# A change to a kernel

A Trainium2 kernel in raw Bass. Each change is traced through the code before it is run; then its result is given, and at the end why.

## The inputs

From the reference program:

~~~python
D_MODEL = 1024
BATCH = 1
SEQ = 256
DEPTH = 2
DEC_BATCH = 8
DEC_SEQ = 4
PAST_LEN = 2048
PAGE_SIZE = 128
N_MIXERS = 2
N_CONV_LAYERS = (DEPTH + N_MIXERS - 1) // N_MIXERS
N_RET_LAYERS = DEPTH // N_MIXERS
CONV_DIM = D_MODEL
CONV_WIDTH = 3
RET_HEADS = 4
RET_DK = D_MODEL // RET_HEADS
RET_DV = 2 * RET_DK
RET_CHUNK = 128
ROPE_BASE = 10000.0
N_MEM = 256
XA_HEADS = 4
XA_DIM = D_MODEL // XA_HEADS
XA_WIDTH = XA_HEADS * XA_DIM
N_GROUPS = 4
EXPERTS_PER_GROUP = 8
N_EXPERTS = N_GROUPS * EXPERTS_PER_GROUP
TOP_K_IN_GROUP = 2
EXPERT_FF = 256
EPS = 1e-6
CONV_MIX_W = 3 * CONV_DIM
CONV_IN = CONV_MIX_W + XA_WIDTH
CONV_OUT_IN = CONV_DIM + XA_WIDTH
RET_MIX_W = 2 * RET_HEADS * RET_DK + 2 * RET_HEADS * RET_DV
RET_IN = RET_MIX_W + XA_WIDTH
RET_OUT_IN = RET_HEADS * RET_DV + XA_WIDTH
kernel_name = 'hybrid_conv_retention_hmoe_step'
_drawn_inputs = setup_inputs
def setup_inputs(seed: int = 0) -> dict:
    key = jax.random.key(seed)
    ks = jax.random.split(key, 24)
    f32 = jnp.float32
    def nrm(k, shape, scale):
        return jax.random.normal(k, shape, f32) * scale
    return {
        'x_prompt': nrm(ks[0], (BATCH, SEQ, D_MODEL), 1.0),
        'x_sample': nrm(ks[1], (DEC_BATCH, DEC_SEQ, D_MODEL), 1.0),
        'state_conv': nrm(ks[2], (N_CONV_LAYERS, DEC_BATCH, CONV_WIDTH - 1, CONV_DIM), 1.0),
        'state_ret': nrm(ks[3], (N_RET_LAYERS, DEC_BATCH, RET_HEADS, RET_DK, RET_DV), 0.25),
        'cache_mem_k': nrm(ks[4], (DEPTH, DEC_BATCH, N_MEM, XA_HEADS, XA_DIM), 1.0),
        'cache_mem_v': nrm(ks[5], (DEPTH, DEC_BATCH, N_MEM, XA_HEADS, XA_DIM), 1.0),
        'mem_prompt': nrm(ks[6], (BATCH, N_MEM, D_MODEL), 1.0),
        'norm_mix': 1.0 + nrm(ks[7], (DEPTH, D_MODEL), 0.02),
        'norm_ffn': 1.0 + nrm(ks[8], (DEPTH, D_MODEL), 0.02),
        'mem_norm': 1.0 + nrm(ks[9], (DEPTH, D_MODEL), 0.02),
        'w_mem_kv': nrm(ks[10], (DEPTH, D_MODEL, 2 * XA_WIDTH), D_MODEL ** -0.5),
        'conv_w_in': nrm(ks[11], (N_CONV_LAYERS, D_MODEL, CONV_IN), D_MODEL ** -0.5),
        'conv_w': nrm(ks[12], (N_CONV_LAYERS, CONV_WIDTH, CONV_DIM), CONV_WIDTH ** -0.5),
        'conv_w_out': nrm(ks[13], (N_CONV_LAYERS, CONV_OUT_IN, D_MODEL), CONV_OUT_IN ** -0.5),
        'ret_w_in': nrm(ks[14], (N_RET_LAYERS, D_MODEL, RET_IN), D_MODEL ** -0.5),
        'ret_gn': 1.0 + nrm(ks[15], (N_RET_LAYERS, RET_HEADS * RET_DV), 0.02),
        'ret_w_out': nrm(ks[16], (N_RET_LAYERS, RET_OUT_IN, D_MODEL), RET_OUT_IN ** -0.5),
        'moe_w_group': nrm(ks[17], (DEPTH, D_MODEL, N_GROUPS), D_MODEL ** -0.5),
        'moe_w_router': nrm(ks[18], (DEPTH, D_MODEL, N_EXPERTS), D_MODEL ** -0.5),
        'moe_w_gate_up': nrm(ks[19], (DEPTH, N_EXPERTS, D_MODEL, 2 * EXPERT_FF), D_MODEL ** -0.5),
        'moe_w_down': nrm(ks[20], (DEPTH, N_EXPERTS, EXPERT_FF, D_MODEL), EXPERT_FF ** -0.5),
        'final_norm': 1.0 + nrm(ks[21], (D_MODEL,), 0.02),
    }
def setup_inputs(seed=0):
    import zlib
    import numpy as np
    out = dict(_drawn_inputs(seed))
    spreads = {}
    factors = {'mem_norm': 2.768, 'ret_gn': 3.099, 'final_norm': 2.752}
    for name, (base, spread) in spreads.items():
        noise = np.random.default_rng([zlib.crc32(name.encode()), seed]).standard_normal(out[name].shape)
        drawn = base * np.exp(spread * noise) if base else spread * noise
        out[name] = __import__('jax').numpy.asarray(drawn.astype(out[name].dtype))
    for name, factor in factors.items():
        out[name] = (out[name] * factor).astype(out[name].dtype)
    return out
~~~

## The kernel

This version passes the check below. Parts that the changes do not touch are left out, as marked.

~~~python
from contextlib import ExitStack
import numpy as np
import concourse.bass as bass
from concourse import mybir
F32 = mybir.dt.float32
I32 = mybir.dt.int32
U32 = mybir.dt.uint32
ALU = mybir.AluOpType
ACT = mybir.ActivationFunctionType
AX = mybir.AxisListType
P = 128
D = 1024
KD = D // P
# ... lines 14 to 24 left out
SLOT = 4096
R = 7
SPILL = 6
FILL = 1
CAP = 32
# ... lines 30 to 39 stand in the diff
BLK = [(0, 128), (128, 128), (256, 32)]
LOGG = [float(np.log1p(-np.exp2(-5.0 - h))) for h in range(H)]
SEQ_A = ([("kv0", c) for c in range(4)] + [("cin", c) for c in range(8)] + [("kc0", c) for c in range(4)]
# ... lines 43 to 72 left out
SPLIT = ("gu", (1, 2, 0))
# ... lines 74 to 79 left out
YSUMS, YOUTS = 2 * PACKS + 1, PACKS + 1
def constant_columns():
    cols = [("ident", P), ("ones", P), ("tri", P), ("cos", T), ("sin", T),
# ... lines 83 to 97 left out
CC, NCC = constant_columns()
PC, NPC = parameter_columns()
def build(nc, a):
    with ExitStack() as ctx:
# ... lines 102 to 104 left out
        def S(name):
            if name not in sems:
                sems[name] = ctx.enter_context(nc.semaphore(name))
            return sems[name]
# ... lines 109 to 115 left out
        bank = [ctx.enter_context(nc.psum_tensor(f"bank{i}", [P, 512], F32)) for i in range(8)]
        def C(name, rows=P):
            o, w = CC[name]
            return cst[0:rows, o:o + w]
# ... lines 120 to 122 left out
        def ar(off, n):
            return arena[:, off:off + n]
        def v3(ap, k):
            return ap.rearrange("p (k t) -> p k t", k=k)
        def v4(ap, o, k):
            return ap.rearrange("p (o k n) -> p o k n", o=o, k=k)
        HM1, KTO, VO, SQO, CATO, PHO, QMO = 0, 2048, 4096, 6144, 8448, 15360, 18688
# ... lines 130 to 166 left out
        s1, on = v3(ar(HM1, 1024), 2), v3(ar(HM1 + 1024, 1024), 2)
        ktail, ST = v3(ar(SQO, 512), 2), ar(SQO + 512, 384)
        rot = ar(SQO + 896, 288)
        dec = CATO + 16 * T
        early = v3(ar(CATO + 2048, KD * T), KD)
# ... lines 172 to 199 left out
        router = rt(576)
        wr_sb, lpart = router[:, 0:288], router[:, 288:576]
        ms3, rstd3 = rt(3), rt(3)
# ... lines 203 to 213 stand in the diff
        act_, tg = ar(SQO + 768, FF), ar(SQO + 1024, FF)
# ... lines 215 to 221 stand in the diff
            n = AT[name]
            eng.wait_ge(S(f"landed{n % R}"), 16 * LOADS[name])
            return slot(n % R)
        def beside(name):
            half, waves = SLOT // 2, CC["cos"][0]
            return {0: (ar(CATO + 2048, half), ar(CATO + 4096, half)),
                    1: (ar(KTO, half), ar(VO, half)),
                    2: (ar(CATO + 2048, half), ar(CATO + 4096, half)),
                    3: (hT_[:, 0:half], ar(HM1, half)),
                    4: (hT_[:, 0:half], ar(VO, half)),
                    5: (ar(CATO, 1024), ar(SQO + 768, 1536), ar(QMO + 1472, 512), ar(KTO + 1024, 1024)),
                    6: (ar(CATO, 1024), ar(SQO + 768, 1536), router[:, 0:512], cst[:, waves:waves + 1024]),
                    8: (ar(KTO, SLOT),), 9: (ar(CATO + 2048, SLOT),), 10: (ar(CATO + 2048, SLOT),),
                    11: (hT_[:, 0:half], ar(VO, half))}[EXTRA[name]]
# ... lines 236 to 253 left out
        X_BANKS = (0, 1, 5, 6)
        SPREAD = ((2, 3, 4), (0, 1, 4))
        JOBS = (0, 1, None, 2, 3, 4, 5, 6, 7)
        DECODE = JOBS.index(None)
# ... lines 258 to 352 left out
        def _(sp):
            sp.dma_start(par[:, :], a["par"]).then_inc(S("par_in"), 16)
            half = SLOT // 2
# ... lines 356 to 370 left out
            def spill(L):
                sp.wait_ge(S(f"npass{L}"), 1)
                more = sp.value_load(npass[0:1, L:L + 1], min_val=0, max_val=PASSES - 1)
                with sp.If(more > 0):
                    sp.wait_ge(S("y_added"), KD * PACKS * (L + 1))
                    with sp.Fori(0, more) as p:
                        with sp.Fori(0, PACKS) as i:
                            sp.wait_ge(S(f"spill_dve{L}"), p * (STEP_DVE * PACKS) + i * STEP_DVE + SPILL_DVE["began"])
                            for j in range(SPILL):
                                src = a["gu"][bass.ds(i * 4 + (L * 4 * PACKS + j), 1)] if j < 4 else \
# ... lines 381 to 384 left out
            def load_beside(name):
# ... lines 386 to 412 left out
                src, o = source(name), 0
                for part in beside(name):
                    sp.dma_start(part, src[:, o:o + part.shape[1]]).then_inc(beside_in(name)[0], 16)
                    o += part.shape[1]
            def load_first_half():
# ... lines 418 to 421 left out
                src, o = source(SPLIT), 0
                for part in first_half():
                    sp.dma_start(part, src[:, o:o + part.shape[1]]).then_inc(S("half_home"), 16)
                    o += part.shape[1]
            for name in RING:
# ... lines 427 to 437 left out
                src = source(name)
                if n == 0:
                    sp.dma_start(slot(0)[:, half:SLOT], src[:, half:SLOT]).then_inc(S("landed0"), 16)
                elif name == SPLIT:
                    sp.dma_start(slot(n % R)[:, half:SLOT], src[:, half:SLOT]).then_inc(S(f"landed{n % R}"), 16)
                elif name in SPILL_AT:
                    sp.dma_start(slot(n % R)[:, 0:half], src[:, 0:half]).then_inc(S("last_half"), 16)
                    sp.dma_start(slot(n % R)[:, half:SLOT], src[:, half:SLOT]).then_inc(S(f"landed{n % R}"), 16)
                else:
                    sp.dma_start(slot(n % R)[:, 0:src.shape[1]], src).then_inc(S(f"landed{n % R}"), 16)
# ... lines 448 to 456 left out
        def _(pe):
# ... lines 458 to 464 left out
            def memory_kv(i, j, part=range(2)):
                c, mb = divmod(j, 2)
                src = (hm0, hm1)[i]
                if i == 0 and c == 0:
                    src = hmu
# ... lines 470 to 496 left out
            def attention(i):
                def decode_scores():
                    pe.wait_ge(S("qmask_x"), i + 1)
                    for c in range(4):
                        k2 = landed(pe, (f"kc{i}", c)).rearrange("p (b h m) -> p b h m", b=2, h=8)
                        for bi in range(2):
                            for dt in range(2):
                                for h in range(H):
                                    b = 2 * c + bi
                                    mm = pe.matmul(bank[0][32 * h:32 * h + 32, 0:NM],
                                                   qm[:, 2 * h + dt, 32 * b:32 * b + 32], k2[:, bi, 2 * h + dt, :],
                                                   start=(b == 0 and dt == 0), stop=(b == NB - 1 and dt == 1),
                                                   skip_group_check=True)
# ... lines 510 to 538 left out
                def decode_values(c):
# ... lines 540 to 542 left out
                    for bi in range(2):
                        for mb in range(2):
                            for h in range(H):
                                b = 2 * c + bi
                                mm = pe.matmul(bank[7][32 * h:32 * h + 32, 0:NM],
# ... lines 548 to 550 left out
                                               skip_group_check=True)
# ... lines 552 to 635 left out
            def partial_logits(i, k):
# ... lines 637 to 640 left out
                pe.matmul(bank[6][0:NG + NE, 0:T], wr[:, k, :], hT[:, k, :], start=(k == 0), stop=(k == KD - 2),
                          skip_group_check=True).then_inc(S("partial"), 1)
# ... lines 643 to 665 left out
            def partial_sums(i):
# ... lines 667 to 671 left out
                for b, (t0, n) in enumerate(BLK):
                    pe.matmul(bank[0][0:n, 40 * b:40 * b + E], lpart[0:E, t0:t0 + n], C("ident", E)[:, 0:E],
                              start=(b == 0), stop=False, skip_group_check=True)
            def last_sums(i):
# ... lines 676 to 678 left out
                for b, (t0, n) in enumerate(BLK):
                    mm = pe.matmul(bank[0][0:n, 40 * b:40 * b + E], hT[:, k, t0:t0 + n], wr[:, k, :],
                                   start=False, stop=True, skip_group_check=True)
# ... lines 682 to 685 left out
            def route(i):
                if i == 0:
                    memory_kv(1, 0, (0,))
                else:
                    for _ in range(FILL):
                        pe.matmul(bank[3][:, :], C("ident"), xT_[:, 0:512], start=True, stop=True)
# ... lines 692 to 694 left out
                pe.matmul(ranks[:, 0:2, :], C("tri"), M[:, 0:2, :], start=True, stop=False, skip_group_check=True)
                pe.matmul(ranks[:, 1:3, :], C("ones"), M[:, 0:1, :].to_broadcast([P, 2, NE]), start=False,
                          stop=False, skip_group_check=True)
                pe.matmul(ranks[:, 2, :], C("ones"), M[:, 1, :], start=False, stop=False, skip_group_check=True)
                for g in range(4):
                    pe.matmul(ranks[32 * g:32 * g + 32, 2, :], C("tri", TD)[:, 0:TD], M[0:TD, 2, :], start=False,
                              stop=True, skip_group_check=True)
                pe.matmul(ranks[:, 3, :], C("fold", TD), M[0:TD, 2, :], start=False, stop=True,
                          skip_group_check=True).then_inc(S("ranks"), 1)
                if i == 0:
                    memory_kv(1, 0, (1,))
                else:
                    pe.matmul(bank[3][:, :], C("ident"), xT_[:, 0:512], start=True, stop=True)
            def count_chosen():
                for bb, (t0, n) in enumerate(BLK):
# ... lines 710 to 724 stand in the diff
                if name in EXTRA:
                    pe.wait_ge(*beside_in(name))
                    return blocks(beside(name))
                if name == SPLIT:
                    pe.wait_ge(S("half_home"), 32)
                    return blocks(first_half() + (landed(pe, name)[:, SLOT // 2:SLOT],))
# ... lines 731 to 737 left out
            def gate_up_chunk(c, w, xt):
                for kk in range(2):
                    k = 2 * c + kk
                    for e in range(PK):
                        mm = pe.matmul(bank[2][32 * e:32 * e + 32, :], xt[:, k, 32 * e:32 * e + 32],
                                       w[2 * e + kk],
                                       start=(k == 0), stop=(k == KD - 1), skip_group_check=True)
                return mm
            def down_half(n, w):
                wv = blocks(w) if n == 0 else w[0].rearrange("p (s j n) -> p j s n", s=2, j=2 * PK)
                for f in range(2):
                    for e in range(PK):
                        out = bank[5 + n][32 * e:32 * e + 32, :]
                        mm = pe.matmul(out if n == 0 else v3(out, 2), actT[:, f, 32 * e:32 * e + 32],
                                       wv[2 * e + f] if n == 0 else wv[:, 2 * e + f], start=(f == 0), stop=(f == 1),
                                       skip_group_check=True)
                return mm
            def down_quarter(s, w):
                wv = w.rearrange("p (s e f n) -> p s e f n", s=2, e=PK, f=2)
                for f in range(2):
                    for e in range(PK):
                        mm = pe.matmul(bank[6 - s][32 * e:32 * e + 32, 0:256], actT[:, f, 32 * e:32 * e + 32],
                                       wv[:, s, e, f, :], start=(f == 0), stop=(f == 1), skip_group_check=True)
                return mm
            def keep_warm(n):
                for _ in range(n):
                    pe.matmul(bank[6][:, 0:3 * P], C("ident"), cst[:, 0:3 * P], start=True, stop=True,
                              skip_group_check=True)
            def turn_gates():
                for b, (t0, n) in enumerate(BLK):
                    mm = pe.transpose(bank[7][:, t0:t0 + n], gated_m[0:n, b, :], C("ident", n)[:, 0:n])
                return mm
            def turn_act():
# ... lines 771 to 797 stand in the diff
                        if o == 0:
                            pe.wait_ge(S("y_out_a"), YOUTS * L + i + 1)
                        if o == 0 and i:
# ... lines 801 to 803 left out
                        if o == 6 and i == PACKS - 1:
                            pe.wait_ge(S("y_out_a"), YOUTS * L + YOUTS)
                        if o == 1 and i != PACKS - 2:
                            pe.wait_ge(S("actT_out"), PACKS * L + min(i + 2, PACKS))
# ... lines 808 to 820 left out
                    combine(i, (6, 7))
                    if L == 1:
                        final_sums(range(4, KD), "squared", KD * NORM["final"]).then_inc(S("final_sum"), 1)
# ... lines 824 to 831 stand in the diff
                            if L == 0:
                                keep_warm(3)
                        gate_up_chunk(c, gate_up_landed(L, i, c), xgT).then_inc(S("gu_sum"), 1)
                    pe.wait_ge(S("gated"), PACKS * L + i + 1)
                    pe.wait_ge(S("gt_out"), PACKS * L + i)
                    turn_gates().then_inc(S("gt_turned"), 1)
                    if L == 1:
                        keep_warm(1)
                    pe.wait_ge(S("act_ready"), PACKS * L + i + 1)
                    turn_act().then_inc(S("act_turned"), 1)
                    if L == 1:
                        keep_warm(2)
                    pe.wait_ge(S("actT_out"), PACKS * L + i + 1)
                    down_half(0, down_landed(L, i, 0)).then_inc(S("y_sum"), 1)
# ... lines 846 to 858 stand in the diff
                        pe.wait_ge(S("y_out_d"), PACKS * L + i)
# ... lines 860 to 868 stand in the diff
                        count_chosen()
                    pick(i + 1)
# ... lines 871 to 880 left out
                    pe.wait_ge(S("gated"), PACKS * L + i + 1)
# ... lines 882 to 885 left out
                        pe.wait_ge(S("kv1_out"), 2 * MEMORY_IN[i] + 2)
                    pe.wait_ge(S("act_ready"), PACKS * L + i + 1)
# ... lines 888 to 894 stand in the diff
                with pe.If(more > 0):
                    last_pack()
                    pe.wait_ge(S("y_added"), KD * PACKS * L + KD * PACKS)
                    with pe.Fori(0, more) as p:
                        with pe.Fori(0, PACKS) as i:
                            it = p * PACKS + i
                            pe.wait_ge(S(f"spill_dve{L}"), it * STEP_DVE + SPILL_DVE["selected"])
                            picked_decode()
# ... lines 903 to 911 stand in the diff
                                mm = gate_up_chunk(c, blocks((slot(c),)), xgT_x)
                            mm.then_inc(S(f"spill_pe{L}"), 1)
                            pe.wait_ge(S(f"spill_dve{L}"), it * STEP_DVE + SPILL_DVE["gated"])
                            turn_gates().then_inc(S(f"spill_pe{L}"), 1)
                            pe.wait_ge(S(f"spill_dve{L}"), it * STEP_DVE + SPILL_DVE["act"])
                            turn_act().then_inc(S(f"spill_pe{L}"), 1)
                            pe.wait_ge(S(f"spill_dve{L}"), it * STEP_DVE + SPILL_DVE["actT_out"])
                            for n in range(2):
                                mm = down_half(n, (slot(4 + n),))
                            mm.then_inc(S(f"spill_pe{L}"), 1)
                            pe.wait_ge(S(f"spill_dve{L}"), it * STEP_DVE + SPILL_DVE["gates_out"])
                            pe.wait_ge(S(f"spill_dve{L}"), it * STEP_DVE + SPILL_DVE["rows_out"])
                            for o in range(KD):
                                if o >= 3:
                                    pe.wait_ge(S(f"spill_dve{L}"), it * STEP_DVE + (SPILL_DVE["rows_out"] + o - 2))
                                spread(o, SPREAD[0][o % 3]).then_inc(S(f"spill_pe{L}"), 1)
                            pe.wait_ge(S(f"spill_dve{L}"), it * STEP_DVE + SPILL_DVE["added"])
# ... lines 929 to 937 left out
            def project_in(name, c, src, drained):
                outs = rin_banks(c) if name == "rin" else [bank[4 * (c % 2) + o][:, 0:T] for o in range(4)]
                w = landed(pe, (name, c)).rearrange("p (o k n) -> p o k n", o=4, k=KD)
                for o in range(4):
                    drained(c, o)
                    for k in range(KD):
                        if src is early and o == 0:
                            pe.wait_ge(S("early"), k + 1)
                        mm = pe.matmul(outs[o], w[:, o, k, :], src[:, k, :],
                                       start=(k == 0), stop=(k == KD - 1))
                    mm.then_inc(S(name + "_sum"), 1)
                    if src is early and o == 1:
# ... lines 950 to 1005 left out
            def state_quad(h, n):
                half, dt = divmod(n, 2)
                pe.wait_ge(S("kvar_ready"), 2 * h + half + 1)
# ... lines 1009 to 1073 left out
            def fold_outputs(h):
# ... lines 1075 to 1078 left out
                pe.matmul(bank[4][32 * h:32 * h + 32, :], C("fold")[:, 0:TD], ocr, start=True, stop=True,
                          skip_group_check=True).then_inc(S("d_fold"), 1)
            def values(h):
# ... lines 1082 to 1094 left out
                for k in range(KD):
                    g = slice(32 * (k % 4), 32 * (k % 4) + 32)
                    mm = pe.matmul(bank[6][g, :], hT[:, k, dec_t], w[:, k, :], start=(k < 4), stop=(k >= 4),
                                   skip_group_check=True)
# ... lines 1099 to 1147 left out
            def cross_states(h):
                pe.wait_ge(S("mixing"), rin_mixed("u3", 3 * h + 2))
                for f in range(2):
                    st = landed(pe, ("st", 2 * h + f)).rearrange("p (j d n) -> p j d n", j=4, d=2)
                    for dt in range(2):
                        for j in range(4):
                            b = 4 * f + j
                            pe.matmul(bank[7][32 * j:32 * j + 32, :], qm[:, 2 * h + dt, 32 * b:32 * b + 32],
                                      st[:, j, dt, :], start=(f == 0 and dt == 0), stop=(j > 0 and f == 1 and dt == 1),
                                      skip_group_check=True)
                pe.wait_ge(S("r_std"), h + 1)
                g = slice(32 * h, 32 * h + 32)
                pe.matmul(bank[7][0:TD, :], STd[g, :], vdec[g, :], start=False, stop=True,
                          skip_group_check=True).then_inc(S("d_cross"), 1)
# ... lines 1162 to 1199 left out
        def _(act):
            def squares(name, src, n, ready):
# ... lines 1202 to 1204 left out
                for k in range(KD):
                    ready(k)
                    act.activation(sq[:, k, 0:n], src[:, k, :], ACT.Square).then_inc(S("squared"), 1)
# ... lines 1208 to 1212 left out
            def rows_out(i, k):
# ... lines 1214 to 1220 left out
            def keep_out(i):
                top, side, third, fifth = out_banks()
                for c in range(OUT_CHUNKS[i] - 1):
# ... lines 1224 to 1226 left out
                    act.activation(out_u[i], top, ACT.Copy).then_inc(S("kept"), 1)
# ... lines 1228 to 1238 left out
            def memory_kv():
                for j in (2, 3):
                    act.wait_ge(S("kv_sum"), j + 1)
                    act.activation(KT[:, 2 * j:2 * j + 2, :], v3(bank[j][:, :], 2), ACT.Copy).then_inc(S("kt_out"), 1)
# ... lines 1243 to 1272 left out
            def attention(i):
                act.wait_ge(S("normed"), NORM_DONE[f"mix{i}"])
                act.activation(idle, G("eps")[0:1, :], ACT.Exp)
                def exponential(q):
# ... lines 1277 to 1279 left out
                    src = bank[0] if q == DECODE else bank[1 + JOBS[q] % 2]
                    act.activation(Pm[q % 2], src[:, 0:NM], ACT.Exp, bias=nb_[:, q:q + 1], scale=1.0 / 16,
                                   accum_out=rs[:, q:q + 1]).then_inc(S("exp_done"), 1)
                def turned(q):
# ... lines 1284 to 1287 left out
                    act.activation(PT[h % 2][:, :, tb * P:(tb + 1) * P], v3(bank[3 + q % 2][:, 0:256], 2), ACT.Copy) \
# ... lines 1289 to 1291 left out
                turned(0)
                turned(1)
                exponential(3)
                exponential(4)
                for q in range(5, 9):
                    turned(q - 2)
                    exponential(q)
                turned(7)
                turned(8)
                act.wait_ge(S("dec_pv"), 4 * i + 4)
                act.activation(od, bank[7][:, 0:NM], ACT.Copy).then_inc(S("od_out"), 1)
            def route(i):
                act.wait_ge(S("ffn_sums"), i + 1)
                act.activation(ms3, token_bank[:, 0:3], ACT.Identity, scale=1.0 / D, bias=G("eps")).then_inc(S("ms_tok"), 1)
                rows_out(i, KD - 1)
                act.wait_ge(S("htok_out"), KD * (i + 1))
                act.wait_ge(S("rstd_tok"), i + 1)
                for b, rows in ((2, htok3), (0, htok[0]), (1, htok[1])):
                    act.activation(rows, rows, ACT.Copy, scale=rstd3[:, b:b + 1]).then_inc(S("htok_scaled"), 1)
# ... lines 1311 to 1319 left out
            def last_rows_out(L):
                act.wait_ge(S("y_sum"), YSUMS * L + YSUMS)
                act.activation(yo[:, 768:1024], bank[5][:, 0:256], ACT.Copy).then_inc(S("y_out_a"), 1)
            def experts(L):
# ... lines 1324 to 1336 stand in the diff
                        more = act.value_load(npass[0:1, L:L + 1], min_val=0, max_val=PASSES - 1)
                    act.wait_ge(S("gu_sum"), 4 * PACKS * L + 4 * i + 4)
                    act.activation(tg, bank[2][:, 0:FF], ACT.Tanh, scale=0.5).then_inc(S("tanh"), 1)
                    if i + 1 < PACKS:
                        picked_out(i + 1)
# ... lines 1342 to 1344 left out
                        memory_ahead(2 * MEMORY_IN[i], 2 * MEMORY_IN[i] + 1)
                    act.wait_ge(S("gt_turned"), PACKS * L + i + 1)
# ... lines 1347 to 1354 stand in the diff
                    last_rows_out(0)
                else:
# ... lines 1357 to 1362 left out
                with act.If(more > 0):
                    with act.Fori(0, more) as p:
                        with act.Fori(0, PACKS) as i:
                            it = p * PACKS + i
                            act.wait_ge(S(f"spill_pe{L}"), it * STEP_PE + SPILL_PE["gate_up"])
                            act.activation(tg, bank[2][:, 0:FF], ACT.Tanh, scale=0.5).then_inc(S(f"spill_tanh{L}"), 1)
                            act.wait_ge(S(f"spill_dve{L}"), it * STEP_DVE + SPILL_DVE["added"])
# ... lines 1370 to 1381 left out
            for c in range(8):
# ... lines 1383 to 1386 left out
                act.activation(kept, top, ACT.Copy).then_inc(S("kept"), 1)
                act.wait_ge(S("cin_sum"), 7 * c + 4)
                act.activation(u_sb, top, ACT.Copy).then_inc(S("kept"), 1)
                act.wait_ge(S("cin_sum"), 7 * c + 5)
                act.wait_ge(S("mixing"), mixed_by("c11", c))
                act.activation(kept, fifth, ACT.Copy).then_inc(S("kept"), 1)
                act.wait_ge(S("mixing"), mixed_by("c22", c))
                act.wait_ge(S("mixing"), mixed_by("c21", c))
                act.activation(qx[:, c, :], z[:, 3, :], ACT.Copy).then_inc(S("qx_out0"), 1)
# ... lines 1396 to 1401 left out
            for h in range(H):
                c = 3 * h + 1
                for q in range(2):
                    act.wait_ge(S("rin_sum"), rin_count(c, q + 1))
                    act.activation(vtok[:, q, :], bank[4 + q][:, :], ACT.Copy).then_inc(S("r_vtok"), 1)
                act.wait_ge(S("rin_sum"), rin_count(c, 4))
                act.activation(ocr, bank[6][:, :], ACT.Copy).then_inc(S("r_vpart"), 1)
# ... lines 1409 to 1411 left out
                act.activation(vdec, bank[6][:, :], ACT.Copy).then_inc(S("r_vdec"), 1)
# ... lines 1413 to 1417 left out
                for dt in range(2):
# ... lines 1419 to 1421 left out
                    act.activation(s1[:, dt, :], bank[2 + dt][:, :], ACT.Copy).then_inc(S("r_s1out"), 1)
# ... lines 1423 to 1431 left out
                act.activation(ocr, bank[7][:, :], ACT.Copy).then_inc(S("d_ocr"), 1)
# ... lines 1433 to 1437 left out
                act.activation(odec[g, :], bank[4][g, :], ACT.Copy).then_inc(S("d_odec"), 1)
# ... lines 1439 to 1443 left out
            for o in range(4):
                act.wait_ge(S("rin_sum"), rin_count(13, o + 1))
                act.activation(qx[:, 4 + o, :], rin_banks(13)[o], ACT.Copy).then_inc(S("qx_out1"), 1)
# ... lines 1447 to 1457 left out
        def _(dve):
# ... lines 1459 to 1482 left out
            def attention(i, xo, between=lambda: None):
                qd = qx[:, :, TP:T].rearrange("p h (b s) -> p h b s", s=NS)
                dve.tensor_copy(qm_diag, qd).then_inc(S("qmask_x"), 1)
                def maximum(q):
# ... lines 1487 to 1490 left out
                    src = bank[0] if q == DECODE else bank[1 + JOBS[q] % 2]
# ... lines 1492 to 1616 left out
            def route(i):
# ... lines 1618 to 1642 left out
                ranks = v3(bank[5][:, 0:4 * NE], 4)
                dve.scalar_tensor_tensor(out=rk[:, 0:2, :], in0=ranks[:, 0:2, :], scalar=1.0, in1=M[:, 0:2, :],
                                         op0=ALU.add, op1=ALU.mult)
# ... lines 1646 to 1657 stand in the diff
                V_(dve.tensor_tensor(fr, pe2[:, :, 0], pe2[:, :, 1], ALU.add))
                V_(dve.tensor_tensor(fr, fr, gs, ALU.mult))
                V_(dve.reciprocal(fr, fr))
                V_(dve.tensor_scalar(fr, fr, 0.5, None, ALU.mult))
                V_(dve.tensor_tensor(pe2, pe2, fr.unsqueeze(2).to_broadcast([P, 3, 2]), ALU.mult))
                for k in range(2):
                    V_(dve.tensor_tensor(prod[:, :, k, :], oh[:, :, k, :],
                                         pe2[:, :, k].unsqueeze(2).to_broadcast([P, 3, NE]), ALU.mult))
                V_(dve.tensor_tensor(Gm, prod[:, :, 0, :], prod[:, :, 1, :], ALU.add))
# ... lines 1667 to 1676 left out
            def slot_gates(e):
                return dve.tensor_tensor(gated, onehot,
# ... lines 1679 to 1685 left out
            def experts(L):
                def select(i):
                    chosen_slots(PK * i).then_inc(S("selected"), 1)
                def gates(i):
                    dve.wait_ge(S("selected"), PACKS * L + i + 1)
                    slot_gates(PK * i).then_inc(S("gated"), 1)
# ... lines 1692 to 1710 stand in the diff
                for i in range(PACKS):
                    if i == PACKS - 1:
                        dve.wait_ge(S(f"npass{L}"), 1)
# ... lines 1714 to 1718 left out
                    if i + 1 < PACKS:
                        picked_out(i + 1)
                    dve.wait_ge(S("act_turned"), PACKS * L + i + 1)
                    dve.tensor_copy(actT, v3(bank[3][:, 0:FF], 2)).then_inc(S("actT_out"), 1)
# ... lines 1723 to 1729 stand in the diff
                        dve.wait_ge(S("gated"), PACKS * L + i + 2)
                        select(i + 2)
                    if i == PACKS - 1:
# ... lines 1733 to 1741 left out
                    if i == PACKS - 1:
                        dve.tensor_copy(yo[:, 512:768], bank[6][:, 0:256]).then_inc(S("y_out_d"), 1)
                    else:
                        dve.tensor_copy(yo[:, 512:1024], bank[6][:, :]).then_inc(S("y_out_d"), 1)
                add_pack(PACKS - 1, range(4, KD))
                with dve.If(more > 0):
                    dve.wait_ge(S("y_added"), KD * PACKS * L + KD * PACKS)
                    dve.memset(cmx[0:1, :], 0.0).then_inc(S(f"spill_dve{L}"), 1)
                    with dve.Fori(0, more) as p:
                        dve.tensor_scalar(rk, rk, -float(CAP), None, ALU.add).then_inc(S(f"spill_shift{L}"), 1)
                        with dve.Fori(0, PACKS) as i:
                            it = p * PACKS + i
                            dve.wait_ge(S(f"spill_shift{L}"), p + 1)
                            chosen_slots(i * PK).then_inc(S(f"spill_dve{L}"), 1)
                            dve.wait_ge(S(f"spill_dve{L}"), it * STEP_DVE + SPILL_DVE["selected"])
# ... lines 1757 to 1767 stand in the diff
                            dve.wait_ge(S(f"spill_tanh{L}"), it + 1)
                            def settled(ins):
                                ins.then_inc(S(f"spill_dve{L}"), 1)
                                dve.wait_ge(S(f"spill_dve{L}"), it * STEP_DVE + SPILL_DVE["silu"])
                            silu_up(settled).then_inc(S(f"spill_dve{L}"), 1)
                            dve.wait_ge(S(f"spill_pe{L}"), it * STEP_PE + SPILL_PE["act_turned"])
                            dve.tensor_copy(actT, v3(bank[3][:, 0:FF], 2)).then_inc(S(f"spill_dve{L}"), 1)
                            dve.wait_ge(S(f"spill_pe{L}"), it * STEP_PE + SPILL_PE["rows"])
                            for n in range(2):
                                dve.tensor_copy(yo[:, n * 512:(n + 1) * 512], bank[5 + n][:, :]) \
                                   .then_inc(S(f"spill_dve{L}"), 1)
                            for o in range(KD):
                                dve.wait_ge(S(f"spill_pe{L}"), it * STEP_PE + (SPILL_PE["rows"] + o + 1))
                                add_rows(o, SPREAD[0][o % 3]).then_inc(S(f"spill_dve{L}"), 1)
                    dve.wait_ge(S(f"spill_dve{L}"), more * (STEP_DVE * PACKS) + 1)
# ... lines 1783 to 2254 left out
~~~

## The check

Each version is built for the chip and then run in the instruction-level simulator with its race detector on. The run must end, and the outputs must be finite and agree with the reference within bounds. A version can fail by a data race, a semaphore race, a deadlock, NaN or inf, wrong values, a read of memory that it has not written, or a refusal by the build. The simulator fills memory that was never written with NaN and refuses most reads of bytes that still belong to an earlier tile.

## Change 1, to the kernel above

~~~diff
--- before.py
+++ after.py
@@ -30,10 +30,10 @@
 PASSES = -(-T // CAP)
 PK = 4
 PACKS = NE // PK
-SPILL_PE = {"picked": 1, "turned": 2, "gate_up": 3, "gates_turned": 4, "act_turned": 5, "rows": 6}
-SPILL_DVE = {"began": 1, "selected": 2, "gated": 3, "x_out": 7, "xt_out": 9, "gates_out": 10, "silu": 11, "act": 12,
-             "actT_out": 13, "rows_out": 15, "added": 23}
-STEP_PE, STEP_DVE = 14, 22
+SPILL_PE = {"picked": 1, "gate_up": 2, "gates_turned": 3, "act_turned": 4, "rows": 5}
+SPILL_DVE = {"began": 1, "selected": 2, "gated": 3, "xt_out": 7, "gates_out": 8, "silu": 9, "act": 10,
+             "actT_out": 11, "rows_out": 13, "added": 21}
+STEP_PE, STEP_DVE = 13, 20
 FIRST = ((0, 2), (2, 4), (4, 8))
 PIECE = (0, 0, 1, 1, 2, 2, 2, 2)
 BIG = 3.0e38
@@ -203,11 +203,11 @@
         npass = small[:, 60:62].bitcast(I32)
         ROUTE = 1728
         assert ro[0] <= PHO + ROUTE and PHO + ROUTE + 3072 <= 20992
-        XGO = CATO + 2048 + SLOT
+        XGO = CATO + 1024
         htok_ = v3(ar(PHO + ROUTE, 2048), 2)
         htok = [htok_[:, b, :] for b in range(2)]
         htok3 = ar(PHO + ROUTE + 2048, 256)
-        yo, xg = ar(CATO, 1024), ar(CATO + 1024, 1024)
+        yo = ar(CATO, 1024)
         onehot = ar(SQO, 3 * P).rearrange("p (b c s) -> p b c s", b=3, c=PK)
         gated = ar(SQO + 384, 3 * P).rearrange("p (b c s) -> p b c s", b=3, c=PK)
         onehot_m, gated_m = v3(ar(SQO, 3 * P), 3), v3(ar(SQO + 384, 3 * P), 3)
@@ -215,7 +215,9 @@
         actT = v3(ar(SQO + 1280, FF), 2)
         GT = ar(SQO + (KD - 1) * T, T)
         xgT = v3(ar(XGO, 1024), KD)
-        xgT_x, xg_x = v3(ar(HM1, 1024), KD), ar(HM1 + 1024, 1024)
+        xgT_x = v3(ar(HM1, 1024), KD)
+        def picked_bank(m):
+            return v3(bank[X_BANKS[m]][:, 0:256], 2)
         def slot(s):
             return ring[:, s * SLOT:(s + 1) * SLOT]
         def landed(eng, name):
@@ -710,15 +712,20 @@
                     mm = pe.matmul(bank[4][:, 0:NE], C("ones", n), M[0:n, bb, :], start=(bb == 0),
                                    stop=(bb == 2), skip_group_check=True)
                 mm.then_inc(S("counted"), 1)
+            def picked_out_of(m, half):
+                return bank[X_BANKS[m]][:, half * P:(half + 1) * P]
             def picked_decode():
-                for m in range(4):
-                    r = slice(32 * m, 32 * m + 32)
-                    pe.matmul(bank[X_BANKS[m]][:, 0:256], onehot_m[r, 2, :], htok3[r, :], start=True, stop=False,
-                              skip_group_check=True)
+                for half in range(2):
+                    for m in range(4):
+                        r = slice(32 * m, 32 * m + 32)
+                        pe.matmul(picked_out_of(m, half), htok3[r, half * P:(half + 1) * P], onehot_m[r, 2, :],
+                                  start=(half == 0), stop=False, skip_group_check=True)
             def picked_prompt(m):
-                for b in range(2):
-                    mm = pe.matmul(bank[X_BANKS[m]][:, 0:256], onehot_m[:, b, :], htok[b][:, m * 256:(m + 1) * 256],
-                                   start=False, stop=(b == 1), skip_group_check=True)
+                for half in range(2):
+                    k = 2 * m + half
+                    for b in range(2):
+                        mm = pe.matmul(picked_out_of(m, half), htok[b][:, k * P:(k + 1) * P], onehot_m[:, b, :],
+                                       start=False, stop=(b == 1), skip_group_check=True)
                 return mm
             def gate_up_landed(L, i, c):
                 name = ("gu", (L, i, c))
@@ -771,27 +778,18 @@
                 for f in range(2):
                     mm = pe.transpose(bank[3][:, f * P:(f + 1) * P], act_[:, f * P:(f + 1) * P], C("ident"))
                 return mm
-            def turn_picked(n, src):
-                for k in range(4):
-                    mm = pe.transpose(bank[n][:, k * P:(k + 1) * P], src[:, (4 * n + k) * P:(4 * n + k + 1) * P],
-                                      C("ident"))
-                return mm
             def spread(o, b):
                 return pe.matmul(bank[b][:, 0:T], yo[:, o * P:(o + 1) * P], GT, start=True, stop=True)
             def experts(L):
-                def pick(i):
+                def pick(i, pairs=range(4)):
                     pe.wait_ge(S("selected"), PACKS * L + i + 1)
                     if i >= 2:
-                        pe.wait_ge(S("y_out_a"), YOUTS * L + i - 1)
+                        pe.wait_ge(S("y_out_a"), PACKS * L + i - 1)
                         pe.wait_ge(S("y_out_d"), PACKS * L + i - 1)
-                    picked_decode()
-                    for m in range(4):
+                    if 0 in pairs:
+                        picked_decode()
+                    for m in pairs:
                         picked_prompt(m).then_inc(S("x_picked"), 1)
-                def turn_x(i):
-                    for n in range(2):
-                        pe.wait_ge(S("xg_out_a"), 2 * PACKS * L + 2 * i + n + 1)
-                        pe.wait_ge(S("xg_out_d"), 2 * PACKS * L + 2 * i + n + 1)
-                        turn_picked(n, xg).then_inc(S("xg_turned"), 1)
                 def combine(i, part=range(KD)):
                     pe.wait_ge(S("gt_out"), PACKS * L + i + 1)
                     for o in part:
@@ -824,8 +822,9 @@
                 def last_pack():
                     i = PACKS - 1
                     for c in range(1, 4):
+                        pe.wait_ge(S("xt_out_d" if c % 2 else "xt_out_a"), 2 * PACKS * L + 2 * i + c // 2 + 1)
                         if c == 2:
-                            pe.wait_ge(S("xt_out_d"), PACKS * L + i + 1)
+                            pe.wait_ge(S("xt_out_d"), 2 * PACKS * L + 2 * i + 2)
                             combine(i - 1, range(0, 5))
                         if c == 3:
                             combine(i - 1, range(5, KD))
@@ -846,13 +845,11 @@
                     combine(i, range(4))
                     last_quarters()
                 pe.wait_ge(S("htok_scaled"), 3 * (L + 1))
-                pick(0)
-                turn_x(0)
+                pick(0, (0, 1))
                 for i in range(PACKS):
                     if i == PACKS - 1:
                         pe.wait_ge(S(f"npass{L}"), 1)
                         more = pe.value_load(npass[0:1, L:L + 1], min_val=0, max_val=PASSES - 1)
-                    pe.wait_ge(S("xt_out_a"), PACKS * L + i + 1)
                     if i >= 2:
                         pe.wait_ge(S("y_added"), KD * PACKS * L + KD * (i - 1))
                     if i == PACKS - 1:
@@ -860,9 +857,10 @@
                     if i == PACKS - 1 and L == 1:
                         keep_warm(3)
                     for c in range(1 if i == PACKS - 1 else 4):
-                        if c == 2:
-                            pe.wait_ge(S("xt_out_d"), PACKS * L + i + 1)
+                        pe.wait_ge(S("xt_out_d" if c % 2 else "xt_out_a"), 2 * PACKS * L + 2 * i + c // 2 + 1)
                         gate_up_chunk(c, gate_up_landed(L, i, c), xgT).then_inc(S("gu_sum"), 1)
+                        if i == 0 and c < 2:
+                            pick(0, (c + 2,))
                     if i == PACKS - 1:
                         break
                     if i == 0:
@@ -888,7 +886,8 @@
                     turn_act().then_inc(S("act_turned"), 1)
                     if i:
                         combine(i - 1)
-                    turn_x(i + 1)
+                    pe.wait_ge(S("xt_out_a"), 2 * PACKS * L + 2 * i + 4)
+                    pe.wait_ge(S("xt_out_d"), 2 * PACKS * L + 2 * i + 4)
                     pe.wait_ge(S("actT_out"), PACKS * L + i + 1)
                     for n in range(2):
                         down_half(n, down_landed(L, i, n)).then_inc(S("y_sum"), 1)
@@ -903,9 +902,6 @@
                             for m in range(4):
                                 mm = picked_prompt(m)
                             mm.then_inc(S(f"spill_pe{L}"), 1)
-                            pe.wait_ge(S(f"spill_dve{L}"), it * STEP_DVE + SPILL_DVE["x_out"])
-                            turn_picked(0, xg_x)
-                            turn_picked(1, xg_x).then_inc(S(f"spill_pe{L}"), 1)
                             pe.wait_ge(S(f"spill_dve{L}"), it * STEP_DVE + SPILL_DVE["xt_out"])
                             for c in range(4):
                                 pe.wait_ge(S(f"spill_landed{L}"), it * (16 * SPILL) + 16 * SPILL)
@@ -1324,13 +1320,9 @@
                 def picked_out(i):
                     for m in (0, 2):
                         act.wait_ge(S("x_picked"), 4 * PACKS * L + 4 * i + m + 1)
-                        act.activation(xg[:, m * 256:(m + 1) * 256], bank[X_BANKS[m]][:, 0:256], ACT.Copy) \
-                           .then_inc(S("xg_out_a"), 1)
-                def turned_out(i):
-                    act.wait_ge(S("xg_turned"), 2 * PACKS * L + 2 * i + 1)
-                    act.activation(xgT[:, 0:4, :], v3(bank[0][:, :], 4), ACT.Copy).then_inc(S("xt_out_a"), 1)
+                        act.activation(xgT[:, 2 * m:2 * m + 2, :], picked_bank(m), ACT.Copy) \
+                           .then_inc(S("xt_out_a"), 1)
                 picked_out(0)
-                turned_out(0)
                 for i in range(PACKS):
                     if i == PACKS - 1:
                         act.wait_ge(S(f"npass{L}"), 1)
@@ -1347,8 +1339,6 @@
                     if i:
                         act.wait_ge(S("spread"), KD * PACKS * L + KD * i)
                     act.activation(GT, bank[7][:, 0:T], ACT.Copy).then_inc(S("gt_out"), 1)
-                    if i + 1 < PACKS:
-                        turned_out(i + 1)
                     act.wait_ge(S("y_sum"), YSUMS * L + 2 * i + 1)
                     act.activation(yo[:, 0:512], bank[5][:, :], ACT.Copy).then_inc(S("y_out_a"), 1)
                 if L == 0:
@@ -1646,12 +1636,13 @@
                 V_(dve.tensor_copy(M[:, 2, :], ranks[:, 3, :]))
                 V_(dve.scalar_tensor_tensor(out=rk[:, 2, :], in0=ranks[:, 2, :], scalar=1.0, in1=M[:, 2, :],
                                             op0=ALU.add, op1=ALU.mult))
-            def gates_known(i):
+            def maxima_known(i):
                 dve.wait_ge(S("rstd_tok"), i + 1)
                 dve.scalar_tensor_tensor(out=ng, in0=gmax, scalar=-1.0, in1=rstd3, op0=ALU.mult, op1=ALU.mult) \
                    .then_inc(S("gate_maxima"), 1)
                 dve.scalar_tensor_tensor(out=ne, in0=em8[:, :, 0], scalar=-1.0, in1=rstd3, op0=ALU.mult, op1=ALU.mult) \
                    .then_inc(S("gate_maxima"), 1)
+            def gates_known(i):
                 dve.wait_ge(S("gate_exps"), 6 * i + 6)
                 V_(dve.reciprocal(es, es))
                 V_(dve.tensor_tensor(pe2, e8[:, :, 0:2], es.unsqueeze(2).to_broadcast([P, 3, 2]), ALU.mult))
@@ -1692,19 +1683,16 @@
                 def picked_out(i):
                     for m in (1, 3):
                         dve.wait_ge(S("x_picked"), 4 * PACKS * L + 4 * i + m + 1)
-                        dve.tensor_copy(xg[:, m * 256:(m + 1) * 256], bank[X_BANKS[m]][:, 0:256]).then_inc(S("xg_out_d"), 1)
-                def turned_out(i):
-                    dve.wait_ge(S("xg_turned"), 2 * PACKS * L + 2 * i + 2)
-                    dve.tensor_copy(xgT[:, 4:8, :], v3(bank[1][:, :], 4)).then_inc(S("xt_out_d"), 1)
+                        dve.tensor_copy(xgT[:, 2 * m:2 * m + 2, :], picked_bank(m)).then_inc(S("xt_out_d"), 1)
                 def add_pack(i, part=range(KD)):
                     for o in part:
                         dve.wait_ge(S("spread"), KD * PACKS * L + KD * i + o + 1)
                         add_rows(o, SPREAD[i == PACKS - 2][o % 3]).then_inc(S("y_added"), 1)
                 select(0)
+                maxima_known(L)
+                picked_out(0)
                 gates_known(L)
                 gates(0)
-                picked_out(0)
-                turned_out(0)
                 dve.wait_ge(S("gated"), PACKS * L + 1)
                 select(1)
                 passes_known(L)
@@ -1723,7 +1711,6 @@
                     if i and i < PACKS - 1:
                         add_pack(i - 1)
                     if i + 1 < PACKS:
-                        turned_out(i + 1)
                         dve.wait_ge(S("gt_turned"), PACKS * L + i + 1)
                         gates(i + 1)
                     if i + 2 < PACKS:
@@ -1757,11 +1744,7 @@
                             slot_gates(i * PK).then_inc(S(f"spill_dve{L}"), 1)
                             dve.wait_ge(S(f"spill_pe{L}"), it * STEP_PE + SPILL_PE["picked"])
                             for m in range(4):
-                                dve.tensor_copy(xg_x[:, m * 256:(m + 1) * 256], bank[X_BANKS[m]][:, 0:256]) \
-                                   .then_inc(S(f"spill_dve{L}"), 1)
-                            dve.wait_ge(S(f"spill_pe{L}"), it * STEP_PE + SPILL_PE["turned"])
-                            for n in range(2):
-                                dve.tensor_copy(xgT_x[:, 4 * n:4 * n + 4, :], v3(bank[n][:, :], 4)) \
+                                dve.tensor_copy(xgT_x[:, 2 * m:2 * m + 2, :], picked_bank(m)) \
                                    .then_inc(S(f"spill_dve{L}"), 1)
                             dve.wait_ge(S(f"spill_pe{L}"), it * STEP_PE + SPILL_PE["gates_turned"])
                             dve.tensor_copy(GT, bank[7][:, 0:T]).then_inc(S(f"spill_dve{L}"), 1)
~~~

### Trace

1. Hunks in order.
- Constants: SPILL_PE loses "turned", SPILL_DVE loses "x_out", steps become 13 and 20.
- Addresses: XGO moves to CATO+1024, `xg` goes, and `yo` stays at CATO.
- `xg_x` goes and `picked_bank(m)` comes: 256 columns of bank X_BANKS[m], that is 0, 1, 5, 6.
- `picked_decode`/`picked_prompt` swap operands, so tokens arrive already transposed.
- `turn_picked` and `turn_x` go. `pick` gains `pairs`, and its y_out_a wait changes from `YOUTS * L + i - 1` to `PACKS * L + i - 1`.
- `last_pack` and the gate-up loop wait per chunk on xt_out_a/xt_out_d. pick(0) is split in three.
- One pair of waits replaces `turn_x(i + 1)` ahead of down_half.
- The spill loops on TensorE and VectorE drop the turn.
- ScalarE and VectorE `picked_out` copy straight to xgT, and `turned_out` goes.
- `gates_known` is split, with `maxima_known` and picked_out(0) placed first.

2. Spill counts. VectorE in one trip: selected 2, gated 3, four copies to 7, GT 8, silu 9, act 10, actT 11, two rows 13, eight adds 21. Less the initial memset, that is 20. TensorE: picked 1, gate_up 2, gates_turned 3, act_turned 4, rows 5, eight spreads 13. All agree with the new tables.

3. Operands of `pe.matmul(picked_out_of(m, half), htok3[r, half*P:...], onehot_m[r, 2, :]`. The stationary operand is [32,128], the moving one [32,128], the output [128,128]. Both inputs start at partition 32m. The result is feature by slot, with k = 2m+half, which matches `xgT[:, 2*m:2*m+2, :]`. The prompt form uses columns k*P of htok[b], the same features as m*256 + half*128.

Flags: could half 1 with start=False add onto stale data? The Trainium skill's PSUM page says a first_mm matmul clears the bits over the whole 2 KiB bank in the quadrants it writes, so half 0 clears half 1's columns and half 1 overwrites there. The prompt matmuls then add to both. Each m has its own bank, so the different row groups of the decode matmuls do not share one. The values hold.

4. xgT at CATO+1024..2048. `yo` ends at CATO+1024, and the beside regions printed use CATO..+1024 or start at CATO+2048. No overlap is printed. Is xgT rewritten while gate-up reads it? ScalarE calls picked_out(i+1) after `gu_sum >= 4*PACKS*L + 4*i + 4`, so all four chunks are done. VectorE's guard before its picked_out(i+1) is in lines left out.

5. Gate-up waits for pack 0 of layer 0. Chunk 0 waits xt_out_a 1 (m=0), chunk 1 xt_out_d 1 (m=1), chunk 2 xt_out_a 2 (m=2), chunk 3 xt_out_d 2 (m=3). picked_prompt(2) is issued after chunk 0 and picked_prompt(3) after chunk 1, so x_picked counts 1..4 in order of m.

Does VectorE block itself? picked_out(0) waits for x_picked 4, which needs chunks 0 and 1, whose needs are m=0, m=1 and the weights. The gates come later, and TensorE waits for `gated` only after the four chunks. No cycle appears in the printed lines. `gate_exps` needs maxima_known, which now precedes picked_out, so ScalarE's exponentials are not held up by it.

6. Reuse of banks 5 and 6 by down_half: the two waits at 2*PACKS*L+2*i+4 mean both engines have copied out pack i+1, so down_half(i) may write there. For pack 6's combine, SPREAD[1] writes banks 0 and 1. By c == 2, last_pack has waited xt_out_a 2*i+2 and xt_out_d 2*i+2. Those banks are drained.

7. The converse: pick(i+1) writes banks 5 and 6 after down_half(i-1) used them. Bank 5 is drained by ScalarE in `act.activation(yo[:, 0:512], bank[5][:, :], ACT.Copy).then_inc(S("y_out_a"), 1)`, bank 6 by VectorE with y_out_d. How many y_out_a increments per layer? The ScalarE pack loop does one for each of 8 packs, and `last_rows_out(0)` adds a ninth. `YOUTS = PACKS + 1` = 9 is that number, and the combine waits still use `YOUTS * L`.

In layer 0 both forms agree: pick(2) waits for 1, pick(7) for 6. In layer 1 the need before pick(2) is 9+1 = 10, but the new line waits for 8+1 = 9. The ninth increment came from layer 0's last rows. For pick(5) the need is 13 and the wait is 12; for pick(7) it is 15 against 14. The wait is short by exactly one pack in every layer 1 trip from i = 2.

8. Does anything else order ScalarE's pack 0 read of bank 5 before pick(2) in layer 1?
- TensorE issues down_half(0) and down_half(1) of pack 0, then gate-up of pack 1, then pick(2). combine(0), which holds `y_out_a >= YOUTS*L + 1`, comes after pick(2) in trip 1 (`if i: combine(i - 1)`, after turn_act).
- The pack 1 gate-up waits on xt_out_a up to 2*PACKS*L+4. ScalarE makes those in picked_out(1), before its GT copy and its pack 0 copy of bank 5, so they say nothing about that copy.
- `selected` comes from VectorE, made in its trip 0.
- y_out_d >= 8+1 covers VectorE's copy of bank 6. That copy depends on the second down half, not visibly on ScalarE. Lines 1733 to 1741 are left out, but the copy writes other columns of `yo` from another bank.
- The y_added wait begins only at i >= 2 and covers pack i-2, not i-1, so pick(3) is no better placed.

9. The access pair is therefore TensorE writing bank 5, columns 0..255, in `picked_decode` (start=True, m=2), and ScalarE reading bank 5, columns 0..511, across all quadrants. The PSUM page calls any overlap of two engines in one bank and quadrant a collision, and a late ScalarE would also copy picked tokens into `yo`. No printed line orders the two.

10. Weighing. Operands, flags, spill counts and the new xgT waits close. The changed multiplier in pick's y_out_a wait does not: layer 0 is sound, and layer 1's pick(2) is the first unordered one. The counter has a single incrementing engine, so it is not a semaphore race. It is not a hang either, since the wait became weaker. The forecast is a race reported on bank 5 in the second layer. The remaining doubt is an unseen wait among the omitted lines.

Verdict before the run: it fails with a data race (chance of passing: 5 in 100).

### Result

The version failed with a data race.

~~~text
PsumBankConflict: PSUM bank conflict (core 0): PE WRITE(bank5) and the earlier Activation READ(bank5) both use PSUM bank 5, partitions 0-31, and nothing orders them: the earlier instruction is Activation instruction #326 and engine PE is only synchronized with Activation instructions through #324.
Prior Instruction I-6998 : ACT Activation wait:S[y_sum]>=18 out=[dt.float32@arena_set+8448:[[20992, 128], [1, 512]]] in=[dt.float32@bank5_set:[[512, 128], [1, 512]], 0, 1, 0] func=ActivationFunctionType.Copy  update:S[y_out_a]++1
Current Instruction I-5154 :  PE Matmult out=[dt.float32@bank5_set:[[512, 128], [1, 128]]] in=[dt.float32@arena_set+1349888:[[20992, 32], [1, 128]], dt.float32@arena_set+1362624:[[20992, 32], [1, 128]]] start_tensor_calc=True stop_tensor_calc=False tile_size=(32, 128) tile_position=(64, 0) 
~~~

## Trying a fix

Steps 7 to 9 found this fault. Activation's `S[y_sum]>=18` is `YSUMS * 1 + 1`, its layer 1 pack 0 copy of bank 5 and instruction #326. TensorE's knowledge stops at #324, and tile_position (64, 0) marks `picked_decode` with m=2.

~~~diff
--- before.py
+++ after.py
@@ -785,5 +785,5 @@
                     pe.wait_ge(S("selected"), PACKS * L + i + 1)
                     if i >= 2:
-                        pe.wait_ge(S("y_out_a"), PACKS * L + i - 1)
+                        pe.wait_ge(S("y_out_a"), YOUTS * L + i - 1)
                         pe.wait_ge(S("y_out_d"), PACKS * L + i - 1)
                     if 0 in pairs:
~~~

With `YOUTS`, layer 1's `pick(2)` waits for 10, the increment of the named copy, and every later pick gains its missing one. The `y_out_d` wait keeps `PACKS`, matching its one increment per pack. Layer 0 is unchanged and already runs in this order, so a deadlock is unlikely. The remaining risk is a second conflict hidden behind this one, perhaps in VectorE's unprinted wait before it rewrites `xgT`, or in the spill path. Chance of passing: 86 in 100.

The patched version passed the check.

The run confirms that the one restored base orders the bank 5 pair in layer 1 and that no further fault shows in the simulator; the patched version was not run on a chip. The patch cures the fault. It adds only the increment that each layer 1 pick from `pick(2)` on lacked, and of the change it takes back only the base of that wait. The forecast's one `y_out_d` increment per pack rests partly on left-out lines.

## Why change 1 failed

A wait on the semaphore that a copy itself raises covers that copy only if the count reaches the copy's own increment, so its base has to include all the increments of earlier layers. By the code, `last_rows_out(0)` makes that base one larger than `PACKS`. Before the change, `YOUTS * L + i - 1` protected these lines.

The fault is one that a chip can meet too. The PSUM page of the Trainium skill says a TensorE write overlapping a ScalarE read in one bank and quadrant raises `PSUM_COLLISION`, with mostly wrong data for the reader; a copy that comes late could also put picked tokens into `yo`.

The trace in hindsight. The forecast of a race on bank 5 in the second layer was right. Steps 7 and 8 decided it and hold. Step 9 named the right pair but is loose on columns: 0..255 are those of both halves, and the `start=True` matmul that the message prints writes 128 of them. Step 4 left VectorE's guard, and step 8 the omitted lines, unseen; the message settles that no unseen wait orders this pair. The patched version keeps the new xgT placement and operand order, and its pass settles those doubts for the simulator.

To carry over. When a wait's base across layers is edited, count every increment of that semaphore in one layer, including those outside the pack loop, and test the wait in the second layer, since the first layer hides a wrong multiplier.
